# A change to a kernel

A Trainium2 kernel in Tile. Each change is traced through the code before it is run; then its result is given, and at the end why.

## The reference

~~~python
import jax, jax.numpy as jnp
from jax import lax
import numpy as np
D_MODEL = 1024
BATCH = 1
SEQ = 1024
DEPTH = 1
CHUNK = 64
POOL_GROUPS = 4
POOL_WINDOWS = (2, 4, 8, 16)
POOL_WIDTH = D_MODEL // 2
POOL_GROUP_DIM = POOL_WIDTH // POOL_GROUPS
SB_HEAD_DIM = 64
SB_HEADS = D_MODEL // 128
SB_WIDTH = SB_HEADS * SB_HEAD_DIM
SB_BLOCK = 128
MEM_LEN = 256
X_HEADS = 4
X_HEAD_DIM = D_MODEL // 16
X_WIDTH = X_HEADS * X_HEAD_DIM
N_BRANCHES = 3
D_FF = -(-8 * D_MODEL // (3 * 256)) * 256
RMS_EPS = 1e-6
IN_WIDTH = POOL_WIDTH + 3 * SB_WIDTH + X_WIDTH + N_BRANCHES * D_MODEL
kernel_name = "hybrid_pool_stickbreak_memx_block"
def rmsnorm(x, g):
    xf = x.astype(jnp.float32)
    y = xf * lax.rsqrt(jnp.mean(xf * xf, axis=-1, keepdims=True) + RMS_EPS) * g.astype(jnp.float32)
    return y.astype(x.dtype)
def pool_mixer(p, w_mix, scale):
    b, s, _ = p.shape
    pg = p.astype(jnp.float32).reshape(b, s, POOL_GROUPS, POOL_GROUP_DIM)
    c = jnp.concatenate([jnp.zeros((b, 1, POOL_GROUPS, POOL_GROUP_DIM), jnp.float32),
                         jnp.cumsum(pg, axis=1)], axis=1)
    windows = jnp.array(POOL_WINDOWS, jnp.int32)
    t1 = jnp.arange(1, s + 1, dtype=jnp.int32)[:, None]
    lo = jnp.maximum(t1 - windows[None, :], 0)
    g_idx = jnp.arange(POOL_GROUPS, dtype=jnp.int32)[None, :]
    c_lo = c[:, lo, g_idx]
    count = jnp.minimum(t1, windows[None, :]).astype(jnp.float32)
    mixed = (c[:, 1:] - c_lo) / count[None, :, :, None] - pg
    mixed = mixed.astype(p.dtype)
    y = jnp.einsum('bsgc,gcd->bsgd', mixed, w_mix)
    return y.reshape(b, s, POOL_WIDTH) * scale
def stick_breaking_attention(q, k, v):
    b, s, h, dh = q.shape
    nb = s // SB_BLOCK
    scale = 1.0 / float(np.sqrt(dh))
    kf = k.astype(jnp.float32).transpose(0, 2, 1, 3)
    vf = v.astype(jnp.float32).transpose(0, 2, 1, 3)
    qb = q.astype(jnp.float32).transpose(0, 2, 1, 3).reshape(b, h, nb, SB_BLOCK, dh)
    qb = qb.transpose(2, 0, 1, 3, 4)
    key_pos = jnp.arange(s, dtype=jnp.int32)[None, :]
    def one_block(args):
        q_blk, bi = args
        z = jnp.einsum('bhqd,bhkd->bhqk', q_blk, kf) * scale
        qpos = bi * SB_BLOCK + jnp.arange(SB_BLOCK, dtype=jnp.int32)[:, None]
        mask = key_pos < qpos
        log1m = jnp.where(mask, jax.nn.log_sigmoid(-z), 0.0)
        excl = lax.cumsum(log1m, axis=3, reverse=True) - log1m
        a = jnp.where(mask, jnp.exp(jax.nn.log_sigmoid(z) + excl), 0.0)
        return jnp.einsum('bhqk,bhkd->bhqd', a, vf)
    out = lax.map(one_block, (qb, jnp.arange(nb, dtype=jnp.int32)))
    out = out.transpose(1, 0, 3, 2, 4).reshape(b, s, h * dh)
    return out.astype(q.dtype)
def memory_cross_attention(q, mem_n, w_mem_kv):
    b, s = q.shape[:2]
    m = mem_n.shape[1]
    kv = (mem_n @ w_mem_kv).reshape(b, m, 2, X_HEADS, X_HEAD_DIM)
    mk, mv = kv[:, :, 0], kv[:, :, 1]
    scores = jnp.einsum('bshd,bmhd->bhsm', q.astype(jnp.float32), mk.astype(jnp.float32))
    p = jax.nn.softmax(scores / float(np.sqrt(X_HEAD_DIM)), axis=-1)
    out = jnp.einsum('bhsm,bmhd->bshd', p, mv.astype(jnp.float32))
    return out.reshape(b, s, X_WIDTH).astype(q.dtype)
def setup_inputs(seed: int = 0) -> dict:
    key = jax.random.key(seed)
    ks = jax.random.split(key, 20)
    f32 = jnp.float32
    def nrm(k, shape, fan_in):
        return jax.random.normal(k, shape, f32) * (fan_in ** -0.5)
    def gain(k, shape):
        return 1.0 + 0.02 * jax.random.normal(k, shape, f32)
    L = DEPTH
    return {
        "x": jax.random.normal(ks[0], (BATCH, SEQ, D_MODEL), f32),
        "mem": jax.random.normal(ks[1], (BATCH, MEM_LEN, D_MODEL), f32),
        "norm_mix_pre": gain(ks[2], (L, D_MODEL)),
        "w_in": nrm(ks[3], (L, D_MODEL, IN_WIDTH), D_MODEL),
        "w_pool_mix": nrm(ks[4], (L, POOL_GROUPS, POOL_GROUP_DIM, POOL_GROUP_DIM), POOL_GROUP_DIM),
        "pool_scale": gain(ks[5], (L, POOL_WIDTH)),
        "w_pool_o": nrm(ks[6], (L, POOL_WIDTH, D_MODEL), POOL_WIDTH),
        "w_sb_o": nrm(ks[7], (L, SB_WIDTH, D_MODEL), SB_WIDTH),
        "norm_mem": gain(ks[8], (L, D_MODEL)),
        "w_mem_kv": nrm(ks[9], (L, D_MODEL, 2 * X_WIDTH), D_MODEL),
        "w_x_o": nrm(ks[10], (L, X_WIDTH, D_MODEL), X_WIDTH),
        "w_out": nrm(ks[11], (L, D_MODEL, D_MODEL), D_MODEL),
        "norm_mix_post": gain(ks[12], (L, D_MODEL)),
        "norm_ffn_pre": gain(ks[13], (L, D_MODEL)),
        "w_ffn_in": nrm(ks[14], (L, D_MODEL, 2 * D_FF), D_MODEL),
        "w_ffn_out": nrm(ks[15], (L, D_FF, D_MODEL), D_FF),
        "norm_ffn_post": gain(ks[16], (L, D_MODEL)),
    }
def reference(x, mem, norm_mix_pre, w_in, w_pool_mix, pool_scale, w_pool_o, w_sb_o,
              norm_mem, w_mem_kv, w_x_o, w_out, norm_mix_post, norm_ffn_pre,
              w_ffn_in, w_ffn_out, norm_ffn_post):
    b, s, d = x.shape
    h = x
    for l in range(DEPTH):
        n = rmsnorm(h, norm_mix_pre[l])
        proj = n @ w_in[l]
        o0 = POOL_WIDTH
        o1 = o0 + 3 * SB_WIDTH
        o2 = o1 + X_WIDTH
        p_in = proj[..., :o0]
        qkv = proj[..., o0:o1].reshape(b, s, 3, SB_HEADS, SB_HEAD_DIM)
        xq = proj[..., o1:o2].reshape(b, s, X_HEADS, X_HEAD_DIM)
        gates = jax.nn.sigmoid(proj[..., o2:].astype(jnp.float32)).reshape(b, s, N_BRANCHES, d)
        y_pool = pool_mixer(p_in, w_pool_mix[l], pool_scale[l]) @ w_pool_o[l]
        y_sb = stick_breaking_attention(qkv[:, :, 0], qkv[:, :, 1], qkv[:, :, 2]) @ w_sb_o[l]
        mem_n = rmsnorm(mem, norm_mem[l])
        y_x = memory_cross_attention(xq, mem_n, w_mem_kv[l]) @ w_x_o[l]
        merged = (gates[:, :, 0] * y_pool.astype(jnp.float32)
                  + gates[:, :, 1] * y_sb.astype(jnp.float32)
                  + gates[:, :, 2] * y_x.astype(jnp.float32)).astype(h.dtype)
        h = h + rmsnorm(merged @ w_out[l], norm_mix_post[l])
        n2 = rmsnorm(h, norm_ffn_pre[l])
        gu = n2 @ w_ffn_in[l]
        ff = (jax.nn.silu(gu[..., :D_FF]) * gu[..., D_FF:]) @ w_ffn_out[l]
        h = h + rmsnorm(ff, norm_ffn_post[l])
    return h
_drawn_inputs = setup_inputs
def setup_inputs(seed=0):
    import zlib
    import numpy as np
    out = dict(_drawn_inputs(seed))
    spreads = {}
    factors = {'norm_mix_pre': 2.971,
     'pool_scale': 11.564,
     'norm_mem': 8.0,
     'norm_mix_post': 3.515,
     'norm_ffn_pre': 3.311,
     'norm_ffn_post': 17.547}
    for name, (base, spread) in spreads.items():
        noise = np.random.default_rng([zlib.crc32(name.encode()), seed]).standard_normal(out[name].shape)
        drawn = base * np.exp(spread * noise) if base else spread * noise
        out[name] = __import__('jax').numpy.asarray(drawn.astype(out[name].dtype))
    for name, factor in factors.items():
        out[name] = (out[name] * factor).astype(out[name].dtype)
    return out
~~~

## The kernel

This version passes the check below. Parts that the changes do not touch are left out, as marked.

~~~python
from contextlib import ExitStack
import concourse.bass as bass
import concourse.tile as tile
from concourse import mybir
from concourse.masks import make_identity
from concourse._compat import with_exitstack
F32 = mybir.dt.float32
F32R = mybir.dt.float32r
AF = mybir.ActivationFunctionType
ALU = mybir.AluOpType
PSUM = bass.MemoryType.PSUM
P = 128
D = 1024
KT = D // P
S = 1024
C = 512
NC = S // C
MEM = 256
NH = 8
HD = 64
XH = 4
DFF = 2816
NFF = DFF // P
EPS = 1e-6
SCALE = 0.125
LEAD = 8
HOLD = 3
EARLY = 3
PAIRED = 6
FILL_FIRST = 4
FILL_LAST = 8
TB = C // P
G_PRE, G_MEM, G_FPRE, G_POOL = 0, 8, 16, 24
@with_exitstack
def hybrid_block(
    ctx: ExitStack,
    tc: tile.TileContext,
    x: bass.AP,
    x_rows: bass.AP,
    mem: bass.AP,
    gains: bass.AP,
    post: bass.AP,
    w_pool: bass.AP,
    w_pool_l: bass.AP,
    w_q: bass.AP,
    w_k: bass.AP,
    w_v: bass.AP,
    w_xq: bass.AP,
    w_gate: bass.AP,
    w_mix: bass.AP,
    w_pool_o: bass.AP,
    w_sb_o: bass.AP,
    w_mk: bass.AP,
    w_mv: bass.AP,
    w_x_o: bass.AP,
    w_out: bass.AP,
    w_ffn_in: bass.AP,
    w_ffn_out: bass.AP,
    out: bass.AP,
):
    nc = tc.nc
    const = ctx.enter_context(tc.tile_pool(name="const", bufs=1))
    act = ctx.enter_context(tc.tile_pool(name="act", bufs=32))
    wpool = ctx.enter_context(tc.tile_pool(name="w", bufs=6))
    ap_ = ctx.enter_context(tc.tile_pool(name="a", bufs=16))
    b1p = ctx.enter_context(tc.tile_pool(name="b1", bufs=8))
    b2p = ctx.enter_context(tc.tile_pool(name="b2", bufs=8))
    cp = ctx.enter_context(tc.tile_pool(name="c", bufs=12))
    dp = ctx.enter_context(tc.tile_pool(name="d", bufs=6))
    rp = ctx.enter_context(tc.tile_pool(name="r", bufs=4))
    small = ctx.enter_context(tc.tile_pool(name="small", bufs=3))
    dram = ctx.enter_context(tc.tile_pool(name="dram", bufs=1, space=bass.MemoryType.DRAM))
    pa = ctx.enter_context(tc.tile_pool(name="pa", bufs=3, space=PSUM))
    pz = ctx.enter_context(tc.tile_pool(name="pz", bufs=2, space=PSUM))
    pt = ctx.enter_context(tc.tile_pool(name="pt", bufs=2, space=PSUM))
    pv = ctx.enter_context(tc.tile_pool(name="pv", bufs=1, space=PSUM))
    def t_act():
        return act.tile([P, C], F32R, tag="act", name="act")
    def t_a(dt=F32):
        return ap_.tile([P, C], dt, tag="a", name="a")
    def t_b1(dt=F32):
        return b1p.tile([P, C], dt, tag="b1", name="b1")
    def t_b2(dt=F32):
        return b2p.tile([P, C], dt, tag="b2", name="b2")
    def t_c(dt=F32):
        return cp.tile([P, C + 16], dt, tag="c", name="c")
    def t_d(dt=F32):
        return dp.tile([P, C + 16], dt, tag="d", name="d")
    def t_g():
        return small.tile([P, C], F32, tag="g", name="g", bufs=2)
    def t_r(dt=F32):
        return rp.tile([P, C + 16], dt, tag="r", name="r")
    def load(dst, src, queue=nc.sync):
        if dst.dtype == F32R and queue is not nc.gpsimd:
            dst, src = dst.bitcast(F32), src.bitcast(F32)
        tc.keep_in_program_order(queue.dma_start(dst, src))
    def ps_a():
        return pa.tile([P, C], F32, tag="pa", name="pa")
    def ps_z():
        return pz.tile([P, C], F32, tag="pz", name="pz")
    def ps_t():
        return pt.tile([P, C], F32, tag="pt", name="pt")
    def ps_v():
        return pv.tile([P, C], F32, tag="pv", name="pv")
    g_sb = const.tile([P, 28], F32, name="g_sb")
    nc.gpsimd.dma_start(g_sb, gains)
    ident = const.tile([P, P], F32, name="ident")
    make_identity(nc, ident)
    ones = const.tile([P, P], F32, name="ones")
    nc.vector.memset(ones, 1.0)
    mhalf = const.tile([P, 4], F32, name="mhalf")
    nc.vector.memset(mhalf, -0.5)
    zero = const.tile([P, 1], F32, name="zero")
    nc.vector.memset(zero, 0.0)
    warm = const.tile([P, 1], F32, name="warm")
# ... lines 116 to 119 left out
    rcnt = const.tile([P, 16], F32, name="rcnt")
    for k in range(16):
        nc.gpsimd.memset(rcnt[:, k : k + 1], 1.0 / (16 - k))
    def gain(base, k):
        return g_sb[:, base + k : base + k + 1]
    def split(src, n=C, lo=nc.vector, into=None):
        ws = wpool.tile([P, C], F32, tag="ws", name="ws", bufs=3)
        load(ws[:, :n], src)
        if into is None:
            wh = wpool.tile([P, C], F32R, tag="wh", name="wh", bufs=5)
            wl = wpool.tile([P, C], F32R, tag="wl", name="wl", bufs=5)
        else:
            wh, wl = into(), into()
        with tc.high_priority():
            nc.scalar.copy(wh[:, :n], ws[:, :n])
            lo.tensor_sub(wl[:, :n], ws[:, :n], wh[:, :n].bitcast(F32))
        return wh, wl
    def mm3(ps, lh, ll, rh, rl, first, last, onto=False):
        nc.tensor.matmul(ps, lh, rh, start=first, stop=False, skip_group_check=onto)
        nc.tensor.matmul(ps, lh, rl, start=False, stop=False, skip_group_check=onto)
        nc.tensor.matmul(ps, ll, rh, start=False, stop=last, skip_group_check=onto)
    def split_ps(hi, lo, ps):
        nc.scalar.copy(hi, ps)
        nc.vector.tensor_sub(lo, ps, hi.bitcast(F32))
    def inv_root(v, n):
        r = small.tile([P, 4], F32, tag="rc", name="rc")
        nc.gpsimd.tensor_tensor(r[:, :n], v[:, :n], mhalf[:, :n], ALU.pow)
        return r
    def rms_rows(ssum, width, pc, dst):
# ... lines 149 to 153 left out
        v = small.tile([P, 4], F32, tag="rv", name="rv")
        nc.vector.tensor_scalar(v[:, :nb], pc[:, :nb], 1.0 / D, EPS, ALU.mult, ALU.add)
        r = inv_root(v, nb)
        diag = t_r()
        for b in range(nb):
            nc.vector.tensor_scalar(
# ... lines 160 to 166 left out
    xgl = [[None] * NC for _ in range(KT)]
    ssum = [t_r()[:, :C] for _ in range(NC)]
    pp = [[ps_a(), ps_a()], [ps_a(), ps_z()], [ps_z(), ps_v()], [None, None]]
    w_units = [None] * KT
    def pool_step(k):
        wh, wl = w_units[k]
        for g in range(3):
            for c in range(NC):
                gs = slice(g * P, (g + 1) * P)
                mm3(pp[g][c], wh[:, gs], wl[:, gs], xgh[k][c], xgl[k][c], k == 0, k == KT - 1)
    xs = []
    for k in range(KT):
        for c in range(NC):
            if c == 0:
                xr = act.tile([P, C], F32, tag="act", name="act")
                xs.append(xr)
            else:
                xr = t_d()[:, :C]
            load(xr, x[k, c])
            if c == 0:
                w_units[k] = split(w_pool[k], 3 * P)
            nc.scalar.activation(xgh[k][c], xr, AF.Copy, scale=gain(G_PRE, k))
            xgl[k][c] = (t_b1 if k < 4 else t_b2)(F32R)
            nc.vector.scalar_tensor_tensor(
                xgl[k][c], xr, gain(G_PRE, k), xgh[k][c].bitcast(F32), ALU.mult, ALU.subtract
# ... lines 192 to 200 left out
    HK = KT // 2
    A = {n: [None] * HK for n in ("11", "12", "21", "22", "S1", "S2", "S3", "S4")}
    def parts(src, hi, lo, eng=nc.vector):
        nc.scalar.copy(hi, src)
        eng.tensor_sub(lo, src, hi.bitcast(F32))
        return hi, lo
    def normed_x(k, c, t, kept=False):
        if not kept:
            load(t, x[k, c])
        nc.vector.scalar_tensor_tensor(t, t, gain(G_PRE, k), rbc[c], ALU.mult, ALU.mult)
        return t
# ... lines 212 to 216 left out
    for q in range(4):
        h, l = t_act(), t_act()
        for i in range(2):
            k, s = 2 * q + i, slice(i * MEM, (i + 1) * MEM)
# ... lines 221 to 230 left out
    for c in range(NC):
        rb = t_r()[:, :C]
        rms_rows(ssum[c], C, pc[:, c * TB : (c + 1) * TB], rb)
        rbc.append(rb)
        pool_step(4 + c)
        if c == 1:
            first_mk = [split(w_mk[0, half]) for half in range(2)]
            first_gate = [t_g(), t_g()]
            for half in range(2):
                load(first_gate[half], w_gate[KT, half])
        else:
            for q in range(HK):
                A["11"][q] = parts(normed_x(q, 0, xs[q], True), t_act(), t_act())
    for q in range(4):
        sq = t_c()[:, :C]
# ... lines 246 to 253 left out
    for q in range(HK):
        A["12"][q] = parts(normed_x(q + HK, 0, xs[q + HK], True), t_act(), t_act())
    raw_d = [
        [dram.tile([P, C], F32, name=f"raw{g}{c}") for c in range(NC)] for g in range(4)
    ]
    pp[3] = [ps_a(), ps_a()]
    def keep_raw(g, c):
        t = t_c()[:, :C]
        nc.scalar.copy(t, pp[g][c])
        nc.gpsimd.dma_start(raw_d[g][c], t)
# ... lines 264 to 273 left out
    def project(src, m, cs=range(NC), lo=nc.vector, ps=ps_a):
        accs = {c: ps() for c in cs}
        for half in range(2):
            wh, wl = split(src[m, half], lo=lo)
            for c in cs:
                for q in range(4):
                    k, qs = half * 4 + q, slice(q * P, (q + 1) * P)
                    ah, al = A[("1", "2")[c] + ("1", "2")[half]][q]
                    mm3(accs[c], wh[:, qs], wl[:, qs], ah, al, k == 0, k == KT - 1)
        return accs
    def stack_k(ps, n, hi, lo):
        nc.scalar.copy(hi[0][:HD, :n], ps[:HD, :n])
        nc.scalar.copy(hi[1][HD:, :n], ps[HD:, :n])
        nc.vector.tensor_sub(lo[0][:HD, :n], ps[:HD, :n], hi[0][:HD, :n].bitcast(F32))
        nc.vector.tensor_sub(lo[1][HD:, :n], ps[HD:, :n], hi[1][HD:, :n].bitcast(F32))
        for t in (hi, lo):
            nc.gpsimd.dma_start(t[0][HD:, :n], t[0][:HD, :n])
            nc.gpsimd.dma_start(t[1][:HD, :n], t[1][HD:, :n])
    def split_v(ps, n_heads, dst, scale=None):
        v = dst.rearrange("p (a b d) -> p a b d", b=4, d=HD)[:, : n_heads // 2]
        pv_ = ps[:, : n_heads * HD].rearrange("p (a b d) -> p a b d", b=2, d=HD)
        if scale is None:
            nc.scalar.copy(v[:, :, 0:4:3, :], pv_)
            nc.vector.tensor_sub(v[:, :, 1:3, :], pv_, v[:, :, 0:4:3, :].bitcast(F32))
# ... lines 298 to 304 left out
    def add_halves(ps, n, e, dst):
        own, other = (slice(0, HD), slice(HD, P)) if e == 0 else (slice(HD, P), slice(0, HD))
        t = small.tile([P, MEM], F32, tag="t", name="t", bufs=2)
        nc.scalar.copy(t[own, :n], ps[other, :n])
        nc.vector.tensor_add(dst[own], ps[own, :n], t[own, :n])
    mkh = [t_c(F32R)[:, :C] for _ in range(2)]
    mkl = [t_c(F32R)[:, :C] for _ in range(2)]
    for p in range(2):
# ... lines 313 to 320 left out
        mk = small.tile([P, MEM], F32, tag="t", name="t", bufs=2)
        nc.vector.tensor_mul(mk, pk[:, :MEM], rmb[:, :MEM])
        stack_k(mk, MEM, hi, lo)
    mv = [t_c(F32R)[:, :C] for _ in range(2)]
    pmv = [ps_a(), ps_a()]
    for q in range(4):
        wh, wl = split(w_mv[q])
        for i in range(2):
            k, s = 2 * q + i, slice(i * MEM, (i + 1) * MEM)
            for b in range(2):
                bs = slice(b * P, (b + 1) * P)
                mm3(
                    pmv[b][:, :MEM], mnh[k][:, bs], mnl[k][:, bs], wh[:, s], wl[:, s],
                    k == 0, k == KT - 1,
                )
    for b in range(2):
        split_v(pmv[b], XH, mv[b], rm[:, b : b + 1])
    def w_parts(u, lo=nc.vector):
        wh = wpool.tile([P, C], F32R, tag="wh", name="wh", bufs=5)
        wl = wpool.tile([P, C], F32R, tag="wl", name="wl", bufs=5)
        return parts(u, wh, wl, lo)
    def product(ps, w, a, first=False):
        wh, wl = w
        for q in range(HK):
            qs = slice(q * P, (q + 1) * P)
            ah, al = A[a][q]
            mm3(ps, wh[:, qs], wl[:, qs], ah, al, first and q == 0, q == HK - 1, not first)
    def copied(ps):
        t = t_c()[:, :C]
        nc.scalar.copy(t, ps)
        return t
    def aside():
        if background:
            background.pop(0)()
    background = []
    def quarters(src, m):
        raw = [[None, None], [None, None]]
        for h, i in ((0, 0), (1, 0), (0, 1), (1, 1)):
            raw[h][i] = t_b2()
            load(raw[h][i], src[m + i, h])
        return raw
    def opening(raw, sink, other=ps_a):
        (b11, b12), (b21, b22) = raw
        X, Y = ps_a(), other()
        product(X, w_parts(b11), "11", True)
        p1 = copied(X)
        product(Y, w_parts(b21), "12", True)
        nc.vector.tensor_add(p1, Y, p1)
        sink(0, 0, p1)
        return X
    def pairs(jobs, raws=None):
        raws = raws or [jobs[0][0]()]
        ahead = len(raws)
        opened = [opening(raws[j], jobs[j][1], (ps_a, ps_z)[j]) for j in range(ahead)]
        for j, (_, sink) in enumerate(jobs):
            (b11, b12), (b21, b22) = raws[j]
            if len(raws) == j + 1 < len(jobs):
                raws.append(jobs[j + 1][0]())
            X, Y = opened[j], ps_a()
            t = b11
            nc.vector.tensor_sub(t, b12, t)
            product(Y, w_parts(t), "S1", True)
            s5 = copied(Y)
            aside()
            nc.vector.tensor_sub(t, b22, t)
            product(X, w_parts(t), "S2")
            s2 = copied(X)
            product(Y, w_parts(b22), "S4")
            nc.vector.tensor_add(s2, Y, s2)
            sink(0, 1, s2)
            aside()
            nc.vector.tensor_sub(b12, b22, b12)
            product(X, w_parts(b12), "S3")
            nc.vector.tensor_add(s5, X, s5)
            sink(1, 1, s5)
            nc.vector.tensor_sub(b21, b21, t)
            if len(opened) == j + 1 < len(jobs):
                opened.append(opening(raws[j + 1], jobs[j + 1][1]))
            product(X, w_parts(b21), "22")
            sink(1, 0, X)
            aside()
    gated = [
        [[dram.tile([P, C], F32, name=f"gt{b}{m}{c}") for c in range(NC)] for m in range(KT)]
        for b in range(3)
    ]
    def to_gate(b, m):
        def sink(c, i, t):
            u = t_g() if c == 1 and i == 0 else t
            nc.scalar.activation(u, t, AF.Sigmoid)
            nc.gpsimd.dma_start(gated[b][m + i][c], u)
        return sink
    gate_accs = {}
    def gate_step(t, half, c, w):
        wh, wl = w
        if half == 0:
            gate_accs[t, c] = ps_a()
        for q in range(HK):
            qs = slice(q * P, (q + 1) * P)
            ah, al = A[("1", "2")[c] + ("1", "2")[half]][q]
            mm3(
                gate_accs[t, c], wh[:, qs], wl[:, qs], ah, al,
                half == 0 and q == 0, half == 1 and q == HK - 1,
            )
        if half == 1:
            gt = t_g()
            nc.scalar.activation(gt, gate_accs.pop((t, c)), AF.Sigmoid)
            nc.gpsimd.dma_start(gated[t // KT][t % KT][c], gt)
    def early(m):
        for half in range(2):
            w = w_parts(first_gate[half]) if m == 0 else split(w_gate[KT + m, half])
            gate_step(KT + m, half, 0, w)
    early(0)
    sums, a22 = [None] * HK, [None] * HK
    for q in range(HK):
        room = t_d if q < 3 else t_r
        sums[q], a22[q] = normed_x(q, 1, room()[:, :C]), normed_x(q + HK, 1, room()[:, :C])
        nc.vector.tensor_add(sums[q], sums[q], a22[q])
        A["S1"][q] = parts(sums[q], t_act(), t_act())
    xq_raws = [quarters(w_xq, 0)]
    early(1)
    xq_raws.append(quarters(w_q, 0))
    early(2)
    for q in range(HK):
        nc.vector.tensor_sub(sums[q], sums[q], xs[q])
        A["S2"][q] = parts(sums[q], t_a(F32R), t_a(F32R))
    for q in range(HK):
        u = xs[q + HK]
        nc.vector.tensor_sub(u, u, sums[q])
        A["S4"][q] = parts(u, t_a(F32R), t_a(F32R))
    for q in range(HK):
        nc.vector.tensor_sub(sums[q], a22[q], sums[q])
        A["S3"][q] = parts(sums[q], t_b1(F32R), t_b1(F32R))
    for q in range(HK):
        A["22"][q] = parts(a22[q], t_act(), t_act())
    def part_tiles(name, n):
        return [
            [[dram.tile([P, C], F32R, name=f"{name}{p}{c}{i}") for i in range(2)] for c in range(NC)]
            for p in range(n)
        ]
    xq_d, q_d, k_d = part_tiles("xq", 2), part_tiles("q", 4), part_tiles("k", 4)
    def to_parts(dst, m):
        def sink(c, i, t):
            hi, lo = parts(t, t_d(F32R)[:, :C], t_d(F32R)[:, :C])
            for u, d in zip((hi, lo), dst[m + i][c]):
                nc.gpsimd.dma_start(d, u)
        return sink
    def stacked(dst, src, e):
        r = slice(e * HD, (e + 1) * HD)
        load(dst[:HD], src[e][r])
        load(dst[HD:], src[1 - e][r])
    def twice(dst, src, e):
        for half in (slice(0, HD), slice(HD, P)):
            load(dst[half], src[e * HD : (e + 1) * HD])
    xo_d = [
        [[dram.tile([P, C], F32R, name=f"xo{p}{c}{i}") for i in range(2)] for c in range(NC)]
        for p in range(2)
    ]
    def scores(h, t2):
        if t2 == 0:
            xq[h] = [t_r(F32R)[:, :C] for _ in range(NC)]
            for c in range(NC):
                stacked(xq[h][c], xq_d[h // 2][c], h % 2)
        ms = slice(h % 2 * MEM, (h % 2 + 1) * MEM)
        z, ew = ps_z(), t_c()[:, :C]
        st = small.tile([P, 8], F32, tag="st", name="st")
        for i in range(2):
            b, zs = 2 * (t2 % 2) + i, slice(i * MEM, (i + 1) * MEM)
            q = xq[h][t2 // 2][:, b * P : (b + 1) * P]
            nc.tensor.matmul(z[:, zs], q, mkh[h // 2][:, ms], start=True, stop=False)
            nc.tensor.matmul(z[:, zs], q, mkl[h // 2][:, ms], start=False, stop=True)
            nc.vector.reduce_max(st[:, i : i + 1], z[:, zs], axis=mybir.AxisListType.X)
# ... lines 492 to 503 left out
    def recalled(h, ew, dst):
        ptr = ps_t()
        for i in range(2):
            for b in range(2):
# ... lines 508 to 511 left out
                )
        ah, al = t_d(F32R)[:, :C], t_d(F32R)[:, :C]
        split_ps(ah, al, ptr)
        po = ps_v()
# ... lines 516 to 525 left out
    def recall(n):
        def step():
            h, t2 = units[n]
            if n == 0:
                ready[0] = scores(*units[0])
            if n % 8 == 0:
                xo[:] = [t_g() for _ in range(NC)]
            if n + 1 < len(units):
                ready[n + 1] = scores(*units[n + 1])
            recalled(h, ready.pop(n), xo[t2 // 2][:, (t2 % 2) * MEM : (t2 % 2 + 1) * MEM])
            if n % 8 == 7:
                for c in range(NC):
                    oh, ol = parts(xo[c], t_d(F32R)[:, :C], t_d(F32R)[:, :C])
                    nc.gpsimd.dma_start(xo_d[h // 2][c][0], oh)
                    nc.gpsimd.dma_start(xo_d[h // 2][c][1], ol)
        return step
    ph = [[None] * NC for _ in range(4)]
    pl = [[None] * NC for _ in range(4)]
    ph_d = part_tiles("ph", 4)
    def pooled(g, c):
        def step():
            win = 2 << g
            p_in = t_c()
            load(p_in[:, :C], raw_d[g][c])
            if c == 1:
                nc.vector.memset(p_in[:, C:], 0.0)
            else:
                load(p_in[:, C:], raw_d[g][1][:, :16])
                nc.vector.tensor_mul(p_in[:, C:], p_in[:, C:], rbc[1][:, :16])
            nc.vector.tensor_mul(p_in[:, :C], p_in[:, :C], rbc[c])
            s = p_in
            step_, width = 1, C + 16
            while step_ < win:
                width -= step_
                nxt = t_c()
                nc.vector.tensor_add(nxt[:, :width], s[:, :width], s[:, step_ : step_ + width])
                s = nxt
                step_ *= 2
            e = slice(C - win + 1, C)
            if c == 1:
                fix = small.tile([P, 16], F32, tag="fix", name="fix")
                nc.vector.tensor_mul(fix[:, : win - 1], s[:, e], rcnt[:, 17 - win :])
            mixed = s[:, :C]
            nc.vector.scalar_tensor_tensor(
                mixed, mixed, 1.0 / win, p_in[:, :C], ALU.mult, ALU.subtract
            )
            if c == 1:
                nc.vector.tensor_sub(mixed[:, e], fix[:, : win - 1], p_in[:, e])
            mh, ml = parts(mixed, t_d(F32R)[:, :C], t_d(F32R)[:, :C])
            pm = ps_v()
            gs = slice(g * P, (g + 1) * P)
            mm3(pm, mix_h[:, gs], mix_l[:, gs], mh, ml, True, True)
            hi, lo = t_d(F32R)[:, :C], t_d(F32R)[:, :C]
            nc.scalar.activation(hi, pm, AF.Copy, scale=gain(G_POOL, g))
            nc.vector.scalar_tensor_tensor(
                lo, pm, gain(G_POOL, g), hi.bitcast(F32), ALU.mult, ALU.subtract
            )
            for t, d in zip((hi, lo), ph_d[g][c]):
                nc.gpsimd.dma_start(d, t)
        return step
    heads = {}
    def fetch(p, c):
        if c == 0:
            heads[p] = [[[None] * NC for _ in range(2)] for _ in range(3)]
        qst, kh, kl = heads[p]
        for e in range(2):
            for tiles in (qst, kh, kl):
                tiles[e][c] = t_c(F32R)[:, :C]
            stacked(qst[e][c], q_d[p][c], e)
            twice(kl[e][c], k_d[p][c][1], e)
            twice(kh[e][c], k_d[p][c][0], e)
        if p % 2 == 0 and c == 1:
            for j in range(KT - 1, -1, -1):
                v = v_sb[j][p // 2] = t_a(F32R)
                load(v, v_d[j][p // 2])
    mix_h, mix_l = split(w_mix)
    v_sb = [[None, None] for _ in range(KT)]
    v_d = [
        [dram.tile([P, C], F32R, name=f"v{j}{h}") for h in range(2)] for j in range(KT)
    ]
    def second_q():
        background.extend(recall(n) for n in range(len(units)))
        background.extend(pooled(g, c) for g in range(4) for c in (1, 0))
        background.append(lambda: fetch(0, 0))
        return quarters(w_q, 2)
    pairs(
        [
            (None, to_parts(xq_d, 0)),
            (None, to_parts(q_d, 0)),
            (second_q, to_parts(q_d, 2)),
        ],
        xq_raws,
    )
    pairs([(lambda m=m: quarters(w_k, m), to_parts(k_d, m)) for m in (0, 2)])
    W = C // 2
    raw = [[[None, None], [None, None]], [[None, None], [None, None]]]
    for h, i in ((0, 0), (1, 0), (0, 1), (1, 1)):
        for j in range(2):
            raw[h][i][j] = t_b2()
            for q in range(2):
                load(
# ... lines 627 to 629 left out
    def v_product(banks, ws, a, first=False):
        for b in range(TB):
            ps = banks[b // 2][:, (b % 2) * W : (b % 2 + 1) * W]
            bs = slice(b * P, (b + 1) * P)
            for k in range(HK):
                ah, al = A[a][k]
                wh, wl = ws[k // 2]
                qs = slice((k % 2) * W, (k % 2 + 1) * W)
                mm3(
                    ps, ah[:, bs], al[:, bs], wh[:, qs], wl[:, qs],
                    first and k == 0 and b % 2 == 0, k == HK - 1, not first or b % 2 == 1,
                )
    def two(us):
        return [w_parts(u) for u in us]
    def to_values(c, i, ts):
        for b in range(TB):
            t = t_d(F32R)[:, :C]
            split_v(ts[b // 2][:, (b % 2) * W : (b % 2 + 1) * W], 4, t)
            nc.gpsimd.dma_start(v_d[c * TB + b][i], t)
    def sub2(dst, x_, y_):
        for j in range(2):
            nc.vector.tensor_sub(dst[j], x_[j], y_[j])
    (b11, b12), (b21, b22) = raw
    X, Y = [ps_a(), ps_a()], [ps_a(), ps_z()]
    v_product(Y, two(b21), "12", True)
    p2 = [copied(t) for t in Y]
    aside()
    v_product(X, two(b11), "11", True)
    for i in range(2):
        nc.vector.tensor_add(p2[i], X[i], p2[i])
    to_values(0, 0, p2)
    aside()
    sub2(b11, b12, b11)
    v_product(Y, two(b11), "S1", True)
    s5 = [copied(t) for t in Y]
    aside()
    sub2(b11, b22, b11)
    v_product(X, two(b11), "S2")
    s2 = [copied(t) for t in X]
    aside()
    v_product(Y, two(b22), "S4")
    for i in range(2):
        nc.vector.tensor_add(s2[i], Y[i], s2[i])
    to_values(0, 1, s2)
    aside()
    sub2(b12, b22, b12)
    v_product(X, two(b12), "S3")
    for i in range(2):
        nc.vector.tensor_add(s5[i], X[i], s5[i])
    to_values(1, 1, s5)
    aside()
    sub2(b21, b21, b11)
    v_product(X, two(b21), "22")
    to_values(1, 0, X)
    pairs([(lambda m=m: quarters(w_gate, m), to_gate(0, m)) for m in range(0, PAIRED, 2)])
    while background:
        aside()
    for q in range(HK):
        u = normed_x(q, 1, t_d()[:, :C])
        A["21"][q] = parts(u, t_act(), t_act())
    later = [
        (b * KT + m, half, c)
        for b in range(3)
        for m in range(PAIRED if b == 0 else 0, KT)
        for half in range(2)
        for c in range(1 if b == 1 and m < EARLY else 0, NC)
    ]
    gate_units = list(dict.fromkeys((t, half) for t, half, _ in later))
    gate_w = {}
    def gate_load():
        if gate_units:
            t, half = gate_units.pop(0)
            ws = wpool.tile([P, C], F32, tag="ws", name="ws", bufs=3)
            load(ws, w_gate[t, half])
            gate_w[t, half] = ws
    def fill(n):
        for _ in range(n):
            t, half, c = later.pop(0)
            if gate_w[t, half].__class__ is not tuple:
                gate_w[t, half] = w_parts(gate_w[t, half])
                gate_load()
            gate_step(t, half, c, gate_w[t, half])
    for _ in range(3):
        gate_load()
    def sticks(qst, kh, kl, t2, e):
        att = {}
        carry = {}
        for c in range(t2 // 2, NC):
            rows = {}
            for i in (2 * t2, 2 * t2 + 1):
                qb = qst[e][i // 4][:, (i % 4) * P : (i % 4 + 1) * P]
                lo = (i % 4) * P if c == i // 4 else 0
                z = ps_z()
                nc.tensor.matmul(z[:, lo:], qb, kl[e][c][:, lo:], start=True, stop=False)
                nc.tensor.matmul(z[:, lo:], qb, kh[e][c][:, lo:], start=False, stop=True)
                sg, rest = t_b2(), t_a()
                nc.scalar.activation(rest[:, lo:], z[:, lo:], AF.Sigmoid, scale=-SCALE)
                nc.scalar.activation(sg[:, lo:], z[:, lo:], AF.Sigmoid, scale=SCALE)
                if c == i // 4:
                    for t, at, fill in ((rest, lo, 1.0), (sg, lo, 0.0)):
                        nc.gpsimd.affine_select(
                            t[:, at : at + P], t[:, at : at + P], [[1, P]], ALU.is_gt, fill,
                            base=0, channel_multiplier=-1,
                        )
                rows[i] = lo, sg, rest
            for i, (lo, sg, rest) in rows.items():
                ex = t_r()
                start = 1.0 if c == i // 4 else carry[i][:, C : C + 1]
                if c == i // 4:
                    nc.gpsimd.memset(ex[:, lo : lo + 1], 1.0)
                else:
                    nc.gpsimd.tensor_copy(ex[:, lo : lo + 1], start)
                nc.vector.tensor_tensor_scan(
                    ex[:, lo + 1 : C + 1], rest[:, lo:], zero.broadcast_to([P, C - lo]), start,
                    ALU.mult, ALU.add,
                )
# ... lines 746 to 750 left out
    def values(t2, e, h, att, dst):
        po = ps_v()
        for j2 in range(t2, 4):
# ... lines 754 to 756 left out
            for j in (2 * j2 + 1, 2 * j2):
                rows = [i for i in (2 * t2, 2 * t2 + 1) if j >= i]
                for n, i in enumerate(rows):
# ... lines 760 to 763 left out
                    )
                blocks.append((j, col, len(rows) * P))
                col += len(rows) * P
            ah, al = t_d(F32R), t_d(F32R)
            split_ps(ah[:, :col], al[:, :col], ptr[:, :col])
            for n, (j, at, wd) in enumerate(blocks):
                vs = v_sb[j][h // 4][:, (h % 4) * P : (h % 4 + 1) * P]
                last = j2 == 3 and n == 1
                nc.tensor.matmul(
                    po[:, :wd], vs, al[:, at : at + wd], start=j2 == t2 and n == 0, stop=False
                )
                nc.tensor.matmul(po[:, :wd], vs, ah[:, at : at + wd], start=False, stop=last)
        add_halves(po, MEM, e, dst)
    fill(FILL_FIRST)
    inside = len(later) - FILL_LAST
    done = filled = 0
    share = [15, 11, 7, 3]
# ... lines 781 to 783 left out
    def stick_unit(p, t2, e):
        if (t2, e) == (0, 0):
            fetch(p, 1)
        if (t2, e) == (2, 0) and p < 3:
            fetch(p + 1, 0)
        return sticks(*heads[p], t2, e)
    ahead = stick_unit(*units[0])
    for n, (p, t2, e) in enumerate(units):
        att = ahead
        if n + 1 < len(units):
            ahead = stick_unit(*units[n + 1])
        if e == 0 and t2 == 0:
            for c in range(NC):
                o_sb[p][c] = t_b1()
# ... lines 798 to 803 left out
    def w_merge(m):
        x_unit = split(w_x_o[m // 2], lo=nc.gpsimd) if m % 2 == 0 else merge_w[-1][0]
        merge_w.append(
            (x_unit, split(w_sb_o[m], lo=nc.gpsimd), split(w_pool_o[m], lo=nc.gpsimd))
        )
    merge_w = []
    fill(len(later))
    for c in range(NC):
        for g in range(4):
# ... lines 813 to 819 left out
    for c in range(NC):
        for p in range(4):
            oh[p][c] = t_c(F32R)[:, :C]
            ol[p][c] = t_c(F32R)[:, :C] if c == 0 else t_b2(F32R)
            nc.scalar.copy(oh[p][c], o_sb[p][c])
            nc.vector.tensor_sub(ol[p][c], o_sb[p][c], oh[p][c].bitcast(F32))
# ... lines 826 to 834 left out
    for m in range(KT):
        if m + 1 < KT:
            w_merge(m + 1)
        else:
            early = [split(w_out[0, k], lo=nc.gpsimd) for k in range(2)]
        (xwh, xwl), (wh, wl), (pwh, pwl) = merge_w[m]
        for c in range(NC):
# ... lines 842 to 850 left out
            for q in range(2):
                qs = slice(q * 256 + (m % 2) * P, q * 256 + (m % 2 + 1) * P)
                xh, xl = xo[2 * c + q]
                mm3(px, xwh[:, qs], xwl[:, qs], xh, xl, q == 0, q == 1)
            gt = [t_d()[:, :C] for _ in range(3)]
            for b in range(3):
                load(gt[b], gated[b][m][c])
# ... lines 858 to 861 left out
            nc.vector.tensor_add(gt[1], gt[1], gt[2])
            mgh[m][c], mgl[m][c] = t_act(), t_act()
            nc.scalar.copy(mgh[m][c], gt[1])
            nc.vector.tensor_sub(mgl[m][c], gt[1], mgh[m][c].bitcast(F32))
    def mean_squares(st, v, n):
        nc.gpsimd.tensor_tensor(v[:, :n], st[:, :n], st[:, n : 2 * n], ALU.add)
        nc.gpsimd.tensor_scalar(v[:, :n], v[:, :n], EPS, None, ALU.add)
    hid_d = [[dram.tile([P, C], F32, name=f"hid{t}{h}") for h in range(2)] for t in range(KT)]
# ... lines 870 to 872 left out
    for c in range(NC):
        st = small.tile([P, 8], F32, tag="st1", name="st1")
        for h in range(2):
            ps = [ps_a(), ps_a(), ps_a(), ps_v()] if h == 0 else [ps_z(), ps_z(), ps_t(), ps_t()]
            for k in range(KT):
                wh, wl = early[k] if c == h == 0 and k < 2 else split(w_out[h, k], lo=nc.gpsimd)
                if c == 0 and k == 4:
                    g_post[0][h] = t_r()[:, :C]
                    load(g_post[0][h], post[0:1, h * C : (h + 1) * C].broadcast_to([P, C]))
                for b in range(TB):
                    bs = slice(b * P, (b + 1) * P)
                    mm3(ps[b], mgh[k][c][:, bs], mgl[k][c][:, bs], wh, wl, k == 0, k == KT - 1)
            for b in range(TB):
                t = hid[c * TB + b][h] = t_a()
                nc.vector.tensor_mul(t, ps[b], g_post[0][h])
                sq = t_d()[:, :C]
                nc.scalar.activation(
                    sq, ps[b], AF.Square, scale=1.0 / 32, accum_out=st[:, h * TB + b : h * TB + b + 1]
                )
        v = small.tile([P, 4], F32, tag="rv", name="rv")
        mean_squares(st, v, TB)
        r = inv_root(v, TB)
        st = small.tile([P, 8], F32, tag="st1", name="st1")
        for b in range(TB):
            for h in range(2):
# ... lines 898 to 900 left out
                nc.vector.scalar_tensor_tensor(t, t, r[:, b : b + 1], xr, ALU.mult, ALU.add)
                sq = t_d()[:, :C]
                nc.scalar.activation(
                    sq, t, AF.Square, scale=1.0 / 32, accum_out=st[:, h * TB + b : h * TB + b + 1]
                )
                nc.gpsimd.dma_start(hid_d[c * TB + b][h], t)
        v = small.tile([P, 4], F32, tag="rv", name="rv")
# ... lines 908 to 910 left out
        for b in range(TB):
            for h in range(2):
                hn[b][h] = t_b2()
                nc.vector.tensor_scalar(
                    hn[b][h], hid[c * TB + b][h], r[:, b : b + 1], None, ALU.mult
                )
        def normed(k, tile_):
            pn = ps_z() if c == 0 else ps_t() if k // HK == 0 else ps_v()
            for b in range(TB):
                nc.tensor.transpose(
                    pn[:, b * P : (b + 1) * P], hn[b][k // 4][:, (k % 4) * P : (k % 4 + 1) * P], ident
                )
            raw = tile_()[:, :C]
            nc.scalar.activation(raw, pn, AF.Copy, scale=gain(G_FPRE, k))
            return raw
        if c == 0:
            for k in range(KT):
                raw1[k] = normed(k, t_b1 if k < HK else t_c)
                A["11" if k < HK else "12"][k % HK] = parts(raw1[k], t_act(), t_act())
    def b_half(j, half, up=0, tile_=t_b2):
        u = tile_()
        load(u, w_ffn_in[2 * j + up, half])
        return u
    def opening(j, hold=True, lo=nc.vector):
        X = ps_a() if hold else ps_z()
        Z = ps_z() if j < LEAD else ps_t()
        product(X, split(w_ffn_in[2 * j, 0], lo=lo), "11", True)
        p1 = copied(X)
        product(Z, split(w_ffn_in[2 * j, 1], lo=lo), "12", True)
        g1 = p1 if hold else t_c()[:, :C]
        nc.vector.tensor_add(g1, Z, p1)
        nc.scalar.activation(g1, g1, AF.Silu)
        if hold:
            return X, g1
        d = [dram.tile([P, C], F32, name=f"open{j}_{i}") for i in range(2)]
        nc.gpsimd.dma_start(d[0], p1)
        nc.gpsimd.dma_start(d[1], g1)
        return None, d
# ... lines 949 to 951 left out
    with tc.high_priority():
        for q in range(HK):
            s[q], a22[q] = normed(q, t_a), normed(q + HK, t_d)
            nc.vector.tensor_add(s[q], s[q], a22[q])
            A["S1"][q] = parts(s[q], t_act(), t_act())
        for q in range(HK):
            nc.vector.tensor_sub(s[q], s[q], raw1[q])
            A["S2"][q] = parts(s[q], t_act(), t_act())
        for q in range(HK):
            u = raw1[q + HK]
            nc.vector.tensor_sub(u, u, s[q])
            A["S4"][q] = parts(u, t_a(F32R), t_a(F32R))
        for q in range(HK):
            nc.vector.tensor_sub(s[q], a22[q], s[q])
            A["S3"][q] = parts(s[q], t_b1(F32R), t_b1(F32R))
        for q in range(HK):
            A["22"][q] = parts(a22[q], t_a(F32R), t_a(F32R))
    HF = NFF // 2
    ff_d = {
        n: [dram.tile([P, C], F32, name=f"ff{n}_{k}") for k in range(HF)]
        for n in ("11", "12", "21", "22", "S1", "S2", "S3", "S4")
    }
    def keep(n, k, t):
        nc.gpsimd.dma_start(ff_d[n][k], t)
    def halves(j):
        return [[b_half(j, i, u) for u in range(2)] for i in range(2)]
    def added(ps, t):
        u = t_c()[:, :C]
        nc.vector.tensor_add(u, ps, t)
        return u
    raw = halves(0)
    for j in range(NFF):
        (b11, b12), (b21, b22) = raw
        X, g1 = opened[j]
        if X is None:
            d = g1
            p1, g1 = t_c()[:, :C], t_c()[:, :C]
            load(p1, d[0])
            load(g1, d[1])
        held = X is not None
        if not held:
            X = ps_a()
# ... lines 994 to 1000 left out
        Y = ps_z()
        t = wpool.tile([P, C], F32, tag="ws", name="ws", bufs=3)
# ... lines 1003 to 1005 left out
        nc.vector.tensor_sub(t, b22, t)
        product(X, w_parts(t), "S2", not held)
        s2 = copied(X) if held else added(X, p1)
        product(Y, w_parts(b22), "S4")
# ... lines 1010 to 1015 left out
        nc.vector.tensor_sub(b21, b21, t)
        if j + 1 < NFF and j + 1 >= LEAD:
            opened.append(opening(j + 1))
        product(X, w_parts(b21), "22")
        g2 = t_d()[:, :C]
        if held:
            nc.scalar.activation(g2, X, AF.Silu)
# ... lines 1023 to 1030 left out
        else:
            keep("12", k, f1)
            keep("22", k, f2)
            u3 = t_d()[:, :C]
            nc.vector.tensor_sub(u3, u1, u2)
            keep("S3", k, u3)
# ... lines 1037 to 1039 left out
            keep("S2", k, u1)
            u4 = t_d()[:, :C]
            nc.vector.tensor_sub(u4, f1, u1)
            keep("S4", k, u4)
    X = [ps_a(), ps_a(), ps_a(), ps_v()]
    Y = [ps_z(), ps_z(), ps_t(), ps_t()]
    slots = [t_a] * 12 + [lambda: act.tile([P, C], F32, tag="act", name="act")] * 32
    wu = {}
    def w_raw(i, h, k):
        if (i, h, k) not in wu:
            u = slots.pop()()
            load(u, w_ffn_out[i * HF + k, h])
            wu[i, h, k] = u
        return wu[i, h, k]
    T = [None] * HF
# ... lines 1055 to 1075 left out
    def a_of(n, k):
        u = t_b2()
        load(u, ff_d[n][k])
        return parts(u, t_d(F32R)[:, :C], t_d(F32R)[:, :C])
    def out_product(banks, a, b, first=False):
        for k in range(HF):
            ah, al = a_of(a, k)
            wh, wl = w_parts(b_of(b, k))
            for i in range(TB):
                bs = slice(i * P, (i + 1) * P)
                mm3(banks[i], ah[:, bs], al[:, bs], wh, wl, first and k == 0, k == HF - 1, not first)
    def add_bank(t, ps):
        nc.vector.tensor_add(t, ps, t)
# ... lines 1089 to 1103 left out
    for h in range(2):
        g_post[1][h] = t_r()[:, :C]
        load(g_post[1][h], post[1:2, h * C : (h + 1) * C].broadcast_to([P, C]))
    def residual(t):
        res = [t_b2(), t_b2()]
        for h in range(2):
            load(res[h], hid_d[t][h])
        return res
    def finish(t, first_ps, res):
        st = small.tile([P, 8], F32, tag="st1", name="st1")
        for h in (1, 0):
            src = first_ps if h == 0 and first_ps is not None else y[t][h]
            sq = t_d()[:, :C]
            nc.scalar.activation(sq, src, AF.Square, scale=1.0 / 32, accum_out=st[:, h : h + 1])
            if src is not y[t][h]:
                y[t][h] = t_c()[:, :C]
            nc.vector.tensor_mul(y[t][h], src, g_post[1][h])
        v = small.tile([P, 4], F32, tag="rv", name="rv")
# ... lines 1122 to 1131 left out
    for k in range(HF):
        u = t_b2()
        load(u, ff_d["22"][k])
        room = [t_act() if k < 8 else t_a(F32R) for _ in range(4)]
        last.append((parts(u, *room[:2]), parts(b_of("T4", k), *room[2:])))
        if k < TB:
            finish(k, None, residual(k))
# ... lines 1139 to 1148 left out
_INS = [
    "x", "x_rows", "mem", "gains", "post", "w_pool", "w_pool_l", "w_q", "w_k", "w_v", "w_xq", "w_gate", "w_mix", "w_pool_o",
    "w_sb_o", "w_mk", "w_mv", "w_x_o", "w_out", "w_ffn_in", "w_ffn_out",
]
def kernel(**inputs):
# ... lines 1154 to 1157 left out
    def columns(w):
        return w.reshape(2, 4, P, -1, P).transpose(3, 0, 2, 1, 4).reshape(-1, 2, P, C)
    def rows(w, per):
        return w.reshape(-1, P, w.shape[1] // (P * per), P * per).transpose(2, 1, 0, 3).reshape(w.shape[1] // (P * per), P, -1)
    def vec(g):
        return g.reshape(-1, P).T
# ... lines 1164 to 1169 left out
    arrays = {
# ... lines 1171 to 1186 left out
        "w_xq": columns(w_in[:, o1:o2]),
        "w_gate": columns(w_in[:, o2:]),
        "w_mix": a["w_pool_mix"][0].transpose(1, 0, 2).reshape(P, C),
        "w_pool_o": rows(a["w_pool_o"][0], 1),
# ... lines 1191 to 1200 left out
    for name in _INS:
        v = np.ascontiguousarray(arrays[name])
        feeds[f"in_{name}_dram"] = v
        args.append(
            nc.dram_tensor(
# ... lines 1206 to 1208 left out
    args.append(nc.dram_tensor("out_0_dram", (KT, P, D), F32, kind="ExternalOutput").ap())
# ... lines 1210 to 1215 left out
~~~

## The check

Each version is built for the chip and then run in the instruction-level simulator with its race detector on. The run must end, and the outputs must be finite and agree with the reference within bounds. A version can fail by a data race, a semaphore race, a deadlock, NaN or inf, wrong values, a read of memory that it has not written, or a refusal by the build. The simulator fills memory that was never written with NaN and refuses most reads of bytes that still belong to an earlier tile. Tile gives a tile its slot at its first write; tiles of one tag take their slots in the order in which the code first writes them, while other ready work may be reordered; a deadlock over slots is found when the kernel is built. The race detector takes semaphore waits and drains, with what follows from them, as order. Queue order serves between TensorE's matmuls and transposes, except in the row-tile case below; on another engine it does not order a compute instruction's write after an earlier compute instruction's read, whatever the distance. It also counts as data races, when nothing orders them, two engines on one PSUM bank and 32-partition quadrant, reads included; two matmuls from different row tiles of one tiling mode into one bank and quadrant; and two Pool instructions in which different Q7 cores both read or both write the same 16 partitions, the cores being counted from each operand's start partition. A wait on an engine's compute instruction covers its earlier compute instructions. Most reads of SBUF or PSUM bytes last written under another tensor's name are refused, padding included.

## Change 1, to the kernel above

~~~diff
--- before.py
+++ after.py
@@ -25,8 +25,8 @@
 SCALE = 0.125
 LEAD = 8
 HOLD = 3
-EARLY = 3
-PAIRED = 6
+EARLY = 4
+PAIRED = 8
 FILL_FIRST = 4
 FILL_LAST = 8
 TB = C // P
@@ -368,14 +368,16 @@
         nc.vector.tensor_add(p1, Y, p1)
         sink(0, 0, p1)
         return X
-    def pairs(jobs, raws=None):
+    def pairs(jobs, raws=None, beside_last=None):
         raws = raws or [jobs[0][0]()]
         ahead = len(raws)
         opened = [opening(raws[j], jobs[j][1], (ps_a, ps_z)[j]) for j in range(ahead)]
         for j, (_, sink) in enumerate(jobs):
             (b11, b12), (b21, b22) = raws[j]
-            if len(raws) == j + 1 < len(jobs):
+            if len(raws) == j + 1 and j + 1 < len(jobs):
                 raws.append(jobs[j + 1][0]())
+            elif beside_last is not None:
+                beside_last()
             X, Y = opened[j], ps_a()
             t = b11
             nc.vector.tensor_sub(t, b12, t)
@@ -440,6 +442,7 @@
     early(1)
     xq_raws.append(quarters(w_q, 0))
     early(2)
+    early(3)
     for q in range(HK):
         nc.vector.tensor_sub(sums[q], sums[q], xs[q])
         A["S2"][q] = parts(sums[q], t_a(F32R), t_a(F32R))
@@ -571,7 +574,7 @@
             )
             if c == 1:
                 nc.vector.tensor_sub(mixed[:, e], fix[:, : win - 1], p_in[:, e])
-            mh, ml = parts(mixed, t_d(F32R)[:, :C], t_d(F32R)[:, :C])
+            mh, ml = parts(mixed, t_r(F32R)[:, :C], t_r(F32R)[:, :C])
             pm = ps_v()
             gs = slice(g * P, (g + 1) * P)
             mm3(pm, mix_h[:, gs], mix_l[:, gs], mh, ml, True, True)
@@ -681,12 +684,15 @@
     sub2(b21, b21, b11)
     v_product(X, two(b21), "22")
     to_values(1, 0, X)
-    pairs([(lambda m=m: quarters(w_gate, m), to_gate(0, m)) for m in range(0, PAIRED, 2)])
+    a21 = []
+    pairs(
+        [(lambda m=m: quarters(w_gate, m), to_gate(0, m)) for m in range(0, PAIRED, 2)],
+        beside_last=lambda: a21.extend(normed_x(q, 1, t_b2()) for q in range(HK)),
+    )
+    for q in range(HK):
+        A["21"][q] = parts(a21[q], t_act(), t_act())
     while background:
         aside()
-    for q in range(HK):
-        u = normed_x(q, 1, t_d()[:, :C])
-        A["21"][q] = parts(u, t_act(), t_act())
     later = [
         (b * KT + m, half, c)
         for b in range(3)
@@ -694,6 +700,7 @@
         for half in range(2)
         for c in range(1 if b == 1 and m < EARLY else 0, NC)
     ]
+    later[:2 * NC] = sorted(later[: 2 * NC], key=lambda n: (n[2], n[1]))
     gate_units = list(dict.fromkeys((t, half) for t, half, _ in later))
     gate_w = {}
     def gate_load():
~~~

### Trace

1. The hunks in order.
   - Constants: `EARLY` goes 3→4 and `PAIRED` 6→8. They set the branch-0 `pairs` job list, the `later` list and its fill counts.
   - `pairs`: gains `beside_last`. The chained test is rewritten, and an `elif` calls the hook.
   - `early(3)`: one more early gate unit (tags ws, wh, wl, pa, g; DRAM `gated[1][3][0]`).
   - `pooled`: `mh, ml` move from tag d to tag r.
   - `A["21"]` source: `normed_x(q, 1, ...)` moves from tag d after the drain into tag b2 inside the last `pairs` job. The `parts` into act run before the drain loop.
   - `later[:2*NC]`: four entries are re-sorted, which alters `gate_units` and the accumulator order.

2. Coverage of gates. Does every `gated[b][m][c]` get written once?
   - Branch 0: `range(0, 8, 2)` gives jobs m = 0, 2, 4, 6. Each sink call writes `gated[0][m + i][c]` for i, c in 0..1, so m = 0..7 are covered. `quarters(w_gate, 6)` reads units 6 and 7.
   - In `later`, `range(8, 8)` is empty for b = 0.
   - Branch 1: `early(0..3)` write c = 0 of t = 8..11. `later` starts at c = 1 for m < 4 and at c = 0 for m = 4..7.
   - Branch 2: `later` covers all of it.
   - The length is 0 + (4·2 + 4·4) + 32 = 56. Nothing is missing or doubled.

3. `pairs` control flow. `len(raws) == j + 1 and j + 1 < len(jobs)` equals the old chain.
   - With four jobs: j=0 has len 1, append; j=1 has len 2, append; j=2 has len 3, append; j=3 has len 4 == 4 but 4 < 4 is false, so the hook runs, exactly once.
   - In the first call len(raws) is 2 at j=0, so the `elif` is reached, but `beside_last` is None there.
   - The q/k calls pass no hook. The flow closes.

4. Slots of b2 (8). Can the four `a21` tiles get room at the start of job 3? raws[3] was loaded at the start of job 2 and holds four. raws[2] held the other four, and its last readers are `product(X, w_parts(b21), "22")` and the subtractions, all written in job 2.
   - The `a21` loads sit on the sync queue in program order and wait for those readers. Does any job 2 work need a load written after them? Job 2's own raws, `fetch(0, 0)` and raws[3] are all loaded earlier in that queue, so no cycle forms.
   - The next b2 writer is `sg` in `sticks`, after `parts(a21[q], ...)` has been written. 4 + 4 = 8 fits.

5. `A["21"]` content and act room. `normed_x(q, 1, t)` loads `x[q, 1]` and multiplies by gain and `rbc[1]`, all SBUF operands on VectorE. c = 1 and half = 0 is key "21", first read by `gate_step` in `fill`.
   - For act (32): "11", "12", "S1" and "22" hold 8 each. The new 8 need S1's slots, whose last reader is `product(Y, w_parts(t), "S1", True)` in job 3, written before the `parts`. The order holds.

6. Is `rbc[1]` still valid, and where does the background list stand? `second_q` runs at j=1 of the first call and adds 16 + 8 + 1 = 25 steps.
   - Asides: 6 in that call, 6 in the k call, 6 in the value section, which makes 18. The gate jobs give 3 each: 19–21 in job 0, 22–24 in job 1, 25 (`fetch(0, 0)`) in job 2.
   - All pooled steps (17–24) therefore precede job 3's use of `rbc[1]`. The drain loop finds nothing, so moving it past the `A["21"]` block alters nothing.

7. Tag r (4 slots) for `mh, ml`. Two slots are `rbc[0]`, `rbc[1]`. `sums[3]` and `a22[3]` took the other two and die with "S3" and "22" before the first `pairs`. Then `xq[h]` takes two per head.
   - Does a pooled step overlap `xq[3]`? The units list is left out. The final `scores` is issued by recall n = 14, and `background.pop(0)` is FIFO, so pooled at position 17 comes after it. With `xq` dead, `mh, ml` have two slots.
   - The next pooled step waits for `mm3(pm, mix_h..., mh, ml)`, which depends on nothing later.
   - Written columns `:C` are the columns the matmul reads. SBUF F32R as moving operand is as before in kind.
   - After job 3 `rbc` ends, and `ex = t_r()` in `sticks` is written later. This fits.

8. Tag c (12) with `fetch(0, 0)`. It takes 3·2 = 6 tiles in job 2 and holds them through job 3, which is now an extra job. `mkh`, `mkl` and `mv` (6 tiles) ended with the recalls. Jobs need p1, s5 and s2, released after their sinks' DMAs, plus the next p1, so about four of the remaining six. `fetch(p, 1)` takes six more only after `pairs`, when those drain. No hold crosses.
   - `fetch(0, 0)` touches no `t_a` tile because `v_sb` needs c == 1, so S2 and S4 keep all 16 slots of tag a through job 3.
   - S3 in b1 is likewise undisturbed until `o_sb`.

9. `early(3)`. The loads go to `w_gate[11, half]`, through `split` with ws of 3. The accumulator takes one of three pa banks, opened at half 0 and closed at half 1.
   - "11" and "12" are already written. `gt = t_g()` needs one of two g slots; `first_gate` ended in `early(0)`, and `xo` takes g only from recall 0 on, later. The DMA out releases it.

10. The re-sort. The first four entries are (8,0,1), (8,1,1), (9,0,1), (9,1,1). The key (c, half) gives (8,0,1), (9,0,1), (8,1,1), (9,1,1).
    - `gate_units` begins (8,0), (9,0), (8,1), (9,1), so the three preloads match the first three uses, and each conversion loads one more in the same order. `gate_w` always has the key.
    - `gate_accs` holds (8,1) and (9,1) at once: two pa banks of three. Per the Trainium skill's PSUM page, a first matmul clears has_written bits only over its own 2 KiB bank, so two open groups in separate banks do not disturb each other.
    - `fill(FILL_FIRST)` with 4 closes both groups. Later entries such as (12,0,0), (12,0,1), (12,1,0), (12,1,1) also open at most two.

11. Fill counts. After the first fill 52 remain, so `inside` = 44. The share lines are partly left out; they follow `inside`, and `fill(len(later))` takes whatever is left. At the end `gate_units` is empty, which `gate_load` tests.

12. PSUM for the added job: job 2's X, Y, then the next X and Y from `opening`. Y's last read there is the s5 copy or the s2 add, before the next opening's writes, so three pa slots suffice. Numerically, units 6 and 7 use the same seven-product scheme as units 0..5 with full split operands, so the error is of the same size.

13. Weighing. No fault was met. The riskiest new access is the `a21` load into b2 during job 3, closed by `product(X, w_parts(b21), "22")` of job 2 being written before it. The second is `mh, ml` in tag r, closed by `background.pop(0)` putting every recall before every pooled step. Some doubt stays on the omitted unit and share lines. The forecast is a pass.

Verdict before the run: it passes the check (chance of passing: 88 in 100).

### Result

The version passed the check.

## Why change 1 passed

A near version produced NaN or inf:

~~~text
NonfiniteError: gt130_917 has 65536 nan elements, 100%
~~~

From that version to this one:

~~~diff
--- before.py
+++ after.py
@@ -443,4 +443,5 @@
     xq_raws.append(quarters(w_q, 0))
     early(2)
+    early(3)
     for q in range(HK):
         nc.vector.tensor_sub(sums[q], sums[q], xs[q])
~~~

The easiest break is the split of the branch-1 gates between two places. With `EARLY = 4`, `for c in range(1 if b == 1 and m < EARLY else 0, NC)` drops c = 0 for m = 0..3 from `later`. Those four tiles are then written only by `early(m)`, and those calls are written out by hand. This version adds `early(3)`, which runs `gate_step(KT + m, half, 0, w)` with t = 11 for both halves. After half 1 it writes `gated[11 // KT][11 % KT][0]`, that is `gated[1][3][0]`.

The near version lacks only that line. The name `gt130` in its message follows `f"gt{b}{m}{c}"`: b = 1, m = 3, c = 0. The 65536 NaN elements are 128 × 512, the whole tile, so nothing wrote any of it. The merge loop still has `load(gt[b], gated[b][m][c])` for it. The message names the tile and the code gives the cause.

The deciding rule comes from the code and the check: each `gated` tile needs a writer before that load, and never-written memory holds NaN. In the earlier kernel `EARLY = 3` matched `early(0)` to `early(2)`. The change of `PAIRED` to 8 is matched automatically, because the `pairs` range and `later` both use it.

On a chip. No chip run of this version is shown, and a pass in the simulator leaves that open.

The trace in hindsight. The forecast was right. Step 2 decided it: "`early(0..3)` write c = 0 of t = 8..11", with `later` starting at c = 1 there; the near version's run shows exactly that pairing failing. Recounted: 8 + 16 + 32 = 56 entries, 25 background steps, and 52 − 8 = 44 for `inside`. Steps 6 and 7 rested on the left-out units list (16 recalls taken) and step 11 on the left-out share lines; the pass settles that these give no failure in the simulator. Step 13 named the b2 loads as the riskiest access, though the hand-written `early(3)` was the more fragile place.

To carry over. When a constant removes work from a generated list because unrolled calls do it earlier, count those calls against the new value and list the writer of every tile that is loaded later.
